# A change to a kernel

A Trainium2 kernel in Tile. Each change is traced through the code before it is run; then its result is given, and at the end why.

## The inputs

From the reference program:

~~~python
D_MODEL = 2048
BATCH = 1
SEQ = 256
DEPTH = 1
HEAD_DIM = 128
BRANCH_W = D_MODEL // 2
N_BRANCH = 3
NSA_HEADS = BRANCH_W // HEAD_DIM
NSA_KV_HEADS = NSA_HEADS // 4
NSA_GROUP = NSA_HEADS // NSA_KV_HEADS
CMP_BLOCK = 32
CMP_STRIDE = 16
SEL_BLOCK = 64
SEL_TOPK = 16
WINDOW = 512
Q_BLOCK = 128
SEL_QCHUNK = 16
SB_HEADS = BRANCH_W // HEAD_DIM
HG_DK = 128
HG_DV = 128
HG_HEADS = BRANCH_W // HG_DV
HG_CHUNK = 64
D_FF = 256 * ((8 * D_MODEL // 3 + 255) // 256)
CONV_W = 3
REL_BUCKETS = 32
REL_MAX_DIST = 128
EPS = 1e-6
NEG = -1e30
TINY = 1e-30
NSA_Q = NSA_HEADS * HEAD_DIM
NSA_KV = NSA_KV_HEADS * HEAD_DIM
NSA_GATE = 3 * NSA_HEADS
SB_W = SB_HEADS * HEAD_DIM
HG_KW = HG_HEADS * HG_DK
HG_VW = HG_HEADS * HG_DV
SPLIT_SIZES = (NSA_Q,) + (NSA_KV,) * 6 + (NSA_GATE,) + (SB_W,) * 3 + (HG_KW, HG_KW, HG_VW, HG_VW, N_BRANCH * D_MODEL)
IN_COLS = sum(SPLIT_SIZES)
N_HEADS = 4
BRANCH_WIDTH = N_HEADS * HEAD_DIM
N_BRANCHES = 4
DIFF_DIM = HEAD_DIM // 2
IDX_HEADS = 16
def setup_inputs(seed=0):
    out = dict(first_inputs(seed))
    for name, value in second_inputs(seed + 1).items():
        if name != "x":
            out[name + "_2"] = value
    return out
def setup_inputs(seed=0):
    import zlib
    import numpy as np
    out = dict(_drawn_inputs(seed))
    spreads = {}
    factors = {'norm_attn': 3.96,
     'nsa_q_gain': 8.0,
     'nsa_k_gain': 8.0,
     'cmp_pos': 8.0,
     'rel_bias': 7.347,
     'hg_norm_gain': 8.0,
     'norm_ffn': 4.158,
     'conv_b': 4.206,
     'diff_lq1_2': 64.0,
     'diff_lk1_2': 6.183,
     'diff_lq2_2': 42.048,
     'diff_lk2_2': 31.096,
     'diff_subln_w_2': 42.788,
     'norm_w_2': 3.713,
     'fox_b_f_2': 8.0}
    for name, (base, spread) in spreads.items():
        noise = np.random.default_rng([zlib.crc32(name.encode()), seed]).standard_normal(out[name].shape)
        drawn = base * np.exp(spread * noise) if base else spread * noise
        out[name] = jnp.asarray(drawn.astype(out[name].dtype))
    for name, factor in factors.items():
        out[name] = (out[name] * factor).astype(out[name].dtype)
    return out
~~~

## The kernel

This version passes the check below. Parts that the changes do not touch are left out, as marked.

~~~python
import math
import numpy as np
import concourse.bass as bass
import concourse.tile as tile
from concourse import mybir
F32 = mybir.dt.float32
F32R = mybir.dt.float32r
I32 = mybir.dt.int32
AF = mybir.ActivationFunctionType
ALU = mybir.AluOpType
AX = mybir.AxisListType
PSUM = bass.MemoryType.PSUM
T, D, P = 256, 2048, 128
KD = D // P
# ... lines 15 to 17 left out
NEG = -1e30
TINY = 1e-30
SCALE = 128.0 ** -0.5
SEGS = ((0, 128, 0), (128, 384, 1))
C1 = {"q": 0, "kc": 1024, "ks": 1536, "kw": 2048, "g": 2560, "qs": 2584, "ks_": 3608, "vs_": 4632,
# ... lines 23 to 29 stand in the diff
    big = 16 + (np.log(d / np.float32(16)) / np.float32(math.log(max_dist / 16)) * np.float32(16)).astype(np.int32)
    return np.where(n < 16, n, np.minimum(big, 31))
CST = {}
def constants():
    cols, at = [], 0
    def put(name, a):
        nonlocal at
        a = np.asarray(a, np.float32).reshape(P, -1)
        CST[name] = (at, a.shape[1])
        at += a.shape[1]
        cols.append(a)
    s, t = np.arange(P)[:, None], np.arange(P)[None, :]
    put("ident", s == t)
# ... lines 43 to 49 stand in the diff
    lev = []
    for h in (1, 2, 4, 8, 16, 32, 64):
        same = s // (2 * h) == t // (2 * h)
        lev.append(same & (s % (2 * h) < h) & (t % (2 * h) >= h))
    put("levels", np.stack(lev, 1))
    put("reset", np.broadcast_to((np.arange(T) % P != 0), (P, T)))
    sel = np.zeros((P, 4, P))
    for h in range(4):
        sel[h, h] = 1.0
# ... lines 59 to 65 stand in the diff
        hot[32, k * 384:(k + 1) * 384] = dist < 0
# ... lines 67 to 78 stand in the diff
    return c128, hot, aug
class Kern:
    def __init__(self, tc, a, taps=None):
# ... lines 82 to 87 left out
    def spawn(self, gen):
        self.bg.append(gen)
        return gen
# ... lines 91 to 102 left out
    def finish(self, *gens):
        while any(g in self.bg for g in gens):
            self.tick()
    def r4(self, shape, dt=F32, name="r4"):
        return self.p4.tile(shape, dt, name=name, tag="r4")
    def ps(self, shape, name="pa"):
        return self.pa.tile(shape, F32, name=name, tag="pa")
    def wk(self, shape, tag, dt=F32, bufs=None):
        return self.work.tile(shape, dt, name=tag, tag=tag, bufs=bufs)
    def small(self, n=8):
        return self.work.tile([P, n], F32, name="sm", tag="sm%d" % n, bufs=16)
    def act(self, out, in_, f, **kw):
        return self.nc.scalar.activation(out, in_, f, **kw)
    def split(self, H, L, src, scale=None):
        if scale is None:
            self.act(H, src, AF.Copy)
            self.nc.vector.tensor_tensor(L, src, H.bitcast(F32), op=ALU.subtract)
        else:
            self.act(H, src, AF.Copy, scale=scale)
            self.nc.vector.scalar_tensor_tensor(L, src, scale, H.bitcast(F32), op0=ALU.mult, op1=ALU.subtract)
    def logsig(self, y, x, t):
        self.act(t, x, AF.Abs)
        self.act(t, t, AF.Exp, scale=-1.0)
        self.act(t, t, AF.Ln, bias=1.0)
        self.nc.vector.scalar_tensor_tensor(y, x, 0.0, t, op0=ALU.min, op1=ALU.subtract)
    def sigmoid(self, y, x, t):
        self.logsig(y, x, t)
        self.act(y, y, AF.Exp)
    def rsqrt(self, out, ms, tmp, newton=True, eps=None):
        v = self.nc.vector
        eps = self.eps[:ms.shape[0]] if eps is None else eps
        self.act(out, ms, AF.Ln, bias=eps)
        self.act(out, out, AF.Exp, scale=-0.5)
        if newton:
            v.scalar_tensor_tensor(tmp, ms, EPS, out, op0=ALU.add, op1=ALU.mult)
            v.tensor_tensor(tmp, tmp, out, op=ALU.mult)
            v.tensor_scalar(tmp, tmp, -0.5, 1.5, op0=ALU.mult, op1=ALU.add)
            v.tensor_tensor(out, out, tmp, op=ALU.mult)
    def load_w(self, srcs, nk, width):
        raw = self.stg.tile([P, 4, 512], F32, name="raw", tag="raw", bufs=3)
# ... lines 143 to 145 left out
        H = self.stg.tile([P, 4, 512], F32R, name="wh", tag="wh", bufs=2)
        L = self.stg.tile([P, 4, 512], F32R, name="wl", tag="wl", bufs=2)
        self.split(H[:, :nk, :width], L[:, :nk, :width], raw[:, :nk, :width])
        return H, L
    def stream(self, srcs, nk, width, pieces, X, ticks=2):
        te = self.nc.tensor
        views = [(o, s.rearrange("(j p) n -> p j n", p=P)) for o, s in srcs]
        for q in range(0, nk, 4):
            m = min(4, nk - q)
            H, L = self.load_w([(o, s[:, q:q + m, :]) for o, s in views], m, width)
            for kind, off, n, out, tb, first, last in pieces:
                for j in range(m):
                    k = q + j
                    x = X(k)
                    st, sp = k == 0 and first, k == nk - 1 and last
# ... lines 161 to 172 left out
        return self.pstr.tile(shape, F32, name="st", tag="st")
    def chunk_b(self, src, nk, X, ev, ntile=4, ticks=2):
        tiles, pieces = [], []
        for i in range(0, ntile, 2):
            m = min(2, ntile - i)
            t = self.pst([P, 2, T])
            tiles.append((i, m, t))
            for u in range(m):
                pieces.append(("B", (i + u) * P, P, t[:, u, :], 0, u == 0, u == m - 1))
        self.stream([(0, src)], nk, ntile * P, pieces, X, ticks)
        for i, m, t in tiles:
            ev(i, t[:, :m, :])
    def chunk_a(self, src, nk, X, ev, width=512, ticks=2):
        tiles, pieces = [], []
        for tb in range(2):
            t = self.pst([P, 512])
            tiles.append((tb, t))
            pieces.append(("A", 0, width, t[:, :width], tb, True, True))
        self.stream([(0, src)], nk, width, pieces, X, ticks)
        for tb, t in tiles:
            ev(tb, t[:, :width])
    def ev_b(self, dst, mul=None):
        def ev(i, ps):
            m = ps.shape[1]
            rb = self.rstd_b[:, None, :].to_broadcast([P, m, T])
            if mul is None:
                self.nc.vector.tensor_tensor(dst[:, i:i + m, :], ps, rb, op=ALU.mult)
            else:
                self.nc.vector.scalar_tensor_tensor(dst[:, i:i + m, :], ps, mul, rb, op0=ALU.mult, op1=ALU.mult)
        return ev
    def ev_a(self, dst):
        def ev(tb, ps):
            self.act(dst[:, tb, :], ps, AF.Copy, scale=self.rstd_t[:, tb:tb + 1])
        return ev
    def setup(self, ctx):
        tc, nc, a = self.tc, self.nc, self.a
        E = ctx.enter_context
        self.cp = E(tc.tile_pool(name="const", bufs=1))
        self.stg = E(tc.tile_pool(name="stg", bufs=2))
        self.p4 = E(tc.tile_pool(name="p4", bufs=25))
        self.work = E(tc.tile_pool(name="work", bufs=2))
        self.pstr = E(tc.tile_pool(name="pstr", bufs=4, space=PSUM))
        self.pa = E(tc.tile_pool(name="pa", bufs=4, space=PSUM))
        self.dram = E(tc.tile_pool(name="dram", bufs=1, space=bass.MemoryType.DRAM))
        nc.scalar.preload_act_table_set("natural_log_exp_and_others")
        self.eps = self.cp.tile([P, 1], F32, name="eps")
# ... lines 219 to 255 stand in the diff
        nc.gpsimd.dma_start(out=rel[:32, 0:8], in_=a["rel_bias"])
        nc.gpsimd.dma_start(out=rel[:32, 8:20], in_=a["rel_bias_2"])
        nc.gpsimd.dma_start(out=rel[32:34, :], in_=a["aug"])
        self.vec = []
        for k, (c0, nh) in enumerate(((0, 8), (8, 12))):
            p1 = self.ps([P, 512])
            nc.tensor.matmul(p1[:nh, :384], lhsT=rel[:, c0:c0 + nh], rhs=hot[:, k * 384:(k + 1) * 384],
                             start=True, stop=True)
            vs = self.wk([P, 384], "pt", bufs=4)
            nc.vector.tensor_copy(vs[:nh], p1[:nh, :384])
# ... lines 266 to 286 stand in the diff
            src = a["conv_w"][0, j] if j < 3 else a["conv_b"][0]
            nc.gpsimd.dma_start(out=rw[:88, :], in_=src.rearrange("(j p) -> j p", p=P))
            pt = self.ps([P, 512])
            nc.tensor.transpose(pt[:, :88], rw[:88, :], self.ident[:88, :88])
            nc.vector.tensor_copy(self.cwt[:, j, :], pt[:, :88])
    def cst_tile(self, name, parts=P):
        at, w = CST[name]
        t = self.r4([P, w], name=name)
        self.nc.gpsimd.dma_start(out=t[:parts], in_=self.a["cst"][:parts, at:at + w])
        return t
    def load_bias(self, k, nh):
        v = self.vec[k]
        self.biases = []
        for h in range(0, nh, 4):
            b, r = self.r4([P, 4, T], name="bias"), self.r4([P, 4, T], name="biasr")
            src = bass.AP(tensor=v.tensor, offset=v.offset + h * 384, ap=[[1, P], [384, 4], [1, T]])
            self.nc.gpsimd.dma_start(out=r, in_=src)
            for i in range(0, 4, 2):
                pb = self.ps([P, 2, T])
                self.nc.tensor.matmul(pb.rearrange("p a t -> p (a t)"), lhsT=self.flip,
# ... lines 307 to 349 stand in the diff
        for i in range(3):
            nc.tensor.transpose(pt[:, i * P:(i + 1) * P], pr[:, i * P:(i + 1) * P], self.ident)
        o = self.wk([P, 384], "pt", bufs=4)
        self.act(o, pt[:, :384], AF.Copy)
# ... lines 354 to 358 left out
    def scores(self, q, k):
        te = self.nc.tensor
        s = self.ps([P, 512])
        te.matmul(s[:, 0:P], lhsT=q[:, 0:P], rhs=k[:, 0:P], start=True, stop=True)
        te.matmul(s[:, P:384], lhsT=q[:, P:T], rhs=k, start=True, stop=True)
        return s
# ... lines 365 to 367 left out
        for lo, hi, i in SEGS:
# ... lines 369 to 371 left out
        for lo, hi, i in SEGS:
# ... lines 373 to 379 left out
        for lo, hi, i in SEGS:
            self.nc.vector.tensor_scalar(e[:, lo:hi], e[:, lo:hi], c[:, i:i + 1], None, op0=ALU.mult)
    def head_norm(self, x, y, n, gains, newton=False):
        nc = self.nc
        for i in range(0, n, 2):
            sq = self.wk([P, 2, T], "sq", bufs=2)
            self.act(sq, x[:, i:i + 2, :], AF.Square)
            pm = self.ps([P, 512])
# ... lines 388 to 398 left out
    def nsa_prep(self, KC, NK):
        nc, v = self.nc, self.nc.vector
        gg = self.wk([P, 4], "gg", bufs=1)
# ... lines 402 to 405 left out
        for j in range(2):
            blk = self.r4([P, 32, 30], name="blk")
            pos = self.gcol["pos"] + 32 * j
            for g in range(2):
                for hf in range(2):
                    src = KC[:, 2 * j + g, hf * 16:hf * 16 + 240].rearrange("p (n l) -> p l n", l=16)
# ... lines 412 to 431 left out
            pt = self.ps([P, 512])
# ... lines 433 to 445 left out
            if j == 0:
                pk = self.ps([P, 512])
                nc.tensor.matmul(pk[:, :30], lhsT=w2, rhs=hj, start=True, stop=True)
                kc = self.wk([P, 30], "kc", bufs=1)
                sq = self.wk([P, 30], "kcs", bufs=1)
                v.tensor_copy(kc, pk[:, :30])
                self.act(sq, kc, AF.Square)
                yield
                pm = self.ps([P, 512])
# ... lines 455 to 462 stand in the diff
                    pk = self.ps([P, 4, P])
                    for h in range(4):
                        nc.tensor.matmul(pk[:, h, :], lhsT=hj[:, g * 4 + h, :], rhs=w2, start=True, stop=True)
                    self.act(self.vcmp[:, g * 4:g * 4 + 4, :], pk, AF.Copy)
            yield
    def nsa_group(self, g, Q, NK, V, G, O):
        nc, v = self.nc, self.nc.vector
# ... lines 470 to 484 stand in the diff
        v.tensor_scalar(m[:, 0, :], m[:, 0, :], -1e29, -1.0, op0=ALU.max, op1=ALU.mult)
        for tb in range(2):
            v.tensor_tensor(pc[:, tb, :, 0:15], pc[:, tb, :, 0:15], m8[0][:, tb, :, None].to_broadcast([P, 4, 15]), op=ALU.add)
        for tb in range(2):
            self.act(pc[:, tb, :, 0:15], pc[:, tb, :, 0:15], AF.Exp)
        v.tensor_reduce(m8[1], pcv, axis=AX.X, op=ALU.add)
        v.tensor_scalar(m[:, 1, :], m[:, 1, :], TINY, None, op0=ALU.max)
        v.reciprocal(m[:, 2, :], m[:, 1, :])
        gv = G.rearrange("p b (h c) -> p b h c", c=3)
        v.tensor_tensor(m8[2], m8[2], gv[:, :, g * 4:g * 4 + 4, 0], op=ALU.mult)
        for tb in range(2):
            v.tensor_tensor(pc[:, tb, :, 0:15], pc[:, tb, :, 0:15], m8[2][:, tb, :, None].to_broadcast([P, 4, 15]), op=ALU.mult)
        yield
        pt = self.ps([P, 512])
        for tb in range(2):
# ... lines 500 to 556 left out
    def hg_group(self, g, q, f, vi, go, O):
        nc, v = self.nc, self.nc.vector
        B = self.r4([P, 4, T], name="hb")
        K = self.r4([P, 4, T], name="hk")
        self.logsig(B, f, K)
        yield
        v.scalar_tensor_tensor(K, f, 0.0, K, op0=ALU.max, op1=ALU.add)
        self.act(K, K, AF.Exp, scale=-1.0)
# ... lines 565 to 568 left out
        self.logsig(go, go, self.r4([P, 4, T], name="lg"))
# ... lines 570 to 584 left out
        for li, hw in enumerate((1, 2, 4, 8, 16, 32, 64)):
            E = self.r4([P, 4, T], name="he")
            w = 2 * hw
            ev, bv, qv, kv = view(E, w), view(b, w), view(q, w), view(K, w)
# ... lines 589 to 609 left out
        E = self.r4([P, 4, T], name="he")
# ... lines 611 to 622 left out
        for h2 in range(0, 4, 2):
# ... lines 624 to 626 left out
            sq = self.wk([P, 2, T], "sq", bufs=2)
            self.act(sq, po, AF.Square)
            yield
            pm = self.ps([P, 2, T])
# ... lines 631 to 640 left out
    def qkv_b(self, w, c0, X, mul=None):
        t = self.r4([P, 4, T], name="qk")
        self.chunk_b(w[:, c0:c0 + 512], KD, X, self.ev_b(t, mul))
        return t
    def v_a(self, w, c0, X):
        t = self.r4([P, 2, 512], name="v")
        self.chunk_a(w[:, c0:c0 + 512], KD, X, self.ev_a(t))
        return t
    def o_tile(self, O, i):
# ... lines 650 to 666 stand in the diff
        o_hg, gens_hg = [None] * 4, []
        for g in range(2):
            f = self.qkv_b(w, C1["fh"] + g * 512, X)
            q = self.qkv_b(w, C1["qh"] + g * 512, X)
            vi = self.v_a(w, C1["ih"] + g * 512, X)
            go = self.qkv_b(w, C1["gh"] + g * 512, X)
            gens_hg.append(self.spawn(self.hg_group(g, q, f, vi, go, o_hg)))
        KC = self.r4([P, 4, T], name="kc")
        self.chunk_b(w[:, C1["kc"]:C1["kc"] + 512], KD, X, self.ev_b(KC))
        NK = self.r4([P, 4, T], name="nk")
        V = self.r4([P, 4, T], name="nv")
        for br, c0 in ((0, C1["ks"]), (1, C1["kw"])):
            pk, pv = self.pst([P, 2, T]), self.pst([P, 2, T])
# ... lines 680 to 685 left out
        prep = self.spawn(self.nsa_prep(KC, NK))
        G = self.wk([P, 2, 24], "ng", bufs=1)
        pg = self.pst([P, 2, 24])
        self.stream([(0, w[:, C1["g"]:C1["g"] + 24])], KD, 24, [("A", 0, 24, pg[:, tb, :], tb, tb == 0, tb == 1) for tb in range(2)], X)
        for tb in range(2):
            v.tensor_scalar(G[:, tb, :], pg[:, tb, :], self.rstd_t[:, tb:tb + 1], None, op0=ALU.mult)
        self.sigmoid(G, G, self.wk([P, 2, 24], "ngt", bufs=1))
        o_nsa, gens = [None] * 4, [prep]
        for g in range(2):
            Q = self.qkv_b(w, C1["q"] + g * 512, X)
# ... lines 696 to 702 stand in the diff
        self.strict = self.cst_tile("strict")
        for g in range(2):
            q = self.qkv_b(w, C1["qs"] + g * 512, X, SCALE)
            k = self.qkv_b(w, C1["ks_"] + g * 512, X)
            vv = self.v_a(w, C1["vs_"] + g * 512, X)
            gens_sb.append(self.spawn(self.sb_group(g, q, k, vv, o_sb)))
        self.finish(*gens)
# ... lines 710 to 749 stand in the diff
        def conv(u, y, ft):
            self.act(y, u, AF.Identity, scale=self.cwt[:, 2, ft:ft + 1], bias=self.cwt[:, 3, ft:ft + 1])
            v.scalar_tensor_tensor(y[:, 1:T], u[:, 0:T - 1], self.cwt[:, 1, ft:ft + 1], y[:, 1:T], op0=ALU.mult, op1=ALU.add)
            v.scalar_tensor_tensor(y[:, 2:T], u[:, 0:T - 2], self.cwt[:, 0, ft:ft + 1], y[:, 2:T], op0=ALU.mult, op1=ALU.add)
        def up(f0, nf):
            for c0 in range(f0, f0 + nf, 4):
                U = self.r4([P, 4, T], name="ug")
                S = self.r4([P, 4, T], name="sg")
                self.chunk_b(wu[:, c0 * P:c0 * P + 512], KD, X, self.ev_b(U))
# ... lines 759 to 762 left out
                self.chunk_b(wu[:, D_FF + c0 * P:D_FF + c0 * P + 512], KD, X, self.ev_b(U2))
                for u in range(4):
                    y = self.wk([P, T], "cv", bufs=2)
                    conv(U2[:, u, :], y, NFT + c0 + u)
                    v.tensor_tensor(S[:, u, :], S[:, u, :], y, op=ALU.mult)
                for u in range(0, 4, 2):
# ... lines 769 to 801 stand in the diff
        o = self.o_tile(Y, h // 2)
        self.split(o[:, h % 2, 0:T], o[:, h % 2, T:2 * T], t)
    def silu_gen(self, z):
        s = self.r4([P, 4, T], name="sz")
        self.sigmoid(s, z, s)
        self.nc.vector.tensor_tensor(z, z, s, op=ALU.mult)
    def dsa_index(self, IQ, ik, wi):
        nc, v = self.nc, self.nc.vector
# ... lines 810 to 821 stand in the diff
                    wc = wi[:, i, hd:hd + 1]
                    if hd == 0:
                        v.tensor_scalar(acc[:, l:hgh], r[:, l:hgh], wc, None, op0=ALU.mult)
                    else:
                        v.scalar_tensor_tensor(acc[:, l:hgh], r[:, l:hgh], wc, acc[:, l:hgh], op0=ALU.mult, op1=ALU.add)
            yield
        sc = self.r4([P, 384], name="sc")
        for l, hgh, i in SEGS:
            v.tensor_tensor(sc[:, l:hgh], acc[:, l:hgh], self.causal[:, P:T] if i == 0 else self.causal, op=ALU.add)
# ... lines 831 to 858 left out
    def fox_heads(self, q, k, vv, sz, Y, fT, cum_t):
# ... lines 860 to 862 left out
        for h2 in range(0, 4, 2):
            pb = self.ps([P, 2, T])
# ... lines 865 to 888 left out
    def diff_heads(self, q, k, vv, sz, Y, lm):
        nc, v = self.nc, self.nc.vector
        self.silu_gen(sz)
# ... lines 892 to 902 stand in the diff
                s, e = es[c]
                rs.append(self.softmax_h(s, 4 + h, e))
# ... lines 905 to 910 left out
            for lo, hi, i in SEGS:
                v.scalar_tensor_tensor(e0[:, lo:hi], e1[:, lo:hi], c1[:, i:i + 1], e0[:, lo:hi], op0=ALU.mult, op1=ALU.add)
# ... lines 913 to 917 left out
            sq = self.wk([P, 2, T], "sq", bufs=2)[:, 0, :]
            self.act(sq, po[:, :T], AF.Square)
            yield
            pm = self.ps([P, 512])
# ... lines 922 to 927 left out
    def dil_heads(self, q, k, vv, sz, Y):
        self.silu_gen(sz)
        for h in range(4):
            s = self.scores(q[:, h, :], k[:, h, :])
# ... lines 932 to 937 left out
            yield
            po = self.ps([P, 512])
# ... lines 940 to 960 stand in the diff
        nc.gpsimd.affine_select(out=self.causal, in_=self.causal, pattern=[[-1, T]], base=P, channel_multiplier=1,
                                compare_op=ALU.is_ge, fill=NEG)
        lam = self.wk([P, 4, 64], "lam", bufs=1)
        for i, nm in enumerate(("diff_lq1_2", "diff_lk1_2", "diff_lq2_2", "diff_lk2_2")):
            nc.gpsimd.dma_start(out=lam[:, i, :], in_=a[nm].to_broadcast([P, 64]))
        l4 = self.small()
        for i in range(2):
            v.tensor_tensor(lam[:, 2 * i, :], lam[:, 2 * i, :], lam[:, 2 * i + 1, :], op=ALU.mult)
            v.tensor_reduce(l4[:, i:i + 1], lam[:, 2 * i, :], axis=AX.X, op=ALU.add)
        self.act(l4[:, 2:4], l4[:, 0:2], AF.Exp)
        nlam = self.cp.tile([P, 1], F32, name="nlam")
        v.tensor_tensor(nlam, l4[:, 3:4], l4[:, 2:3], op=ALU.subtract)
        v.tensor_scalar(nlam, nlam, -0.2, None, op0=ALU.add)
        lm = self.cp.tile([P, 4], F32, name="lm")
# ... lines 975 to 979 left out
        v.tensor_scalar(lm[:, 3:4], lm[:, 3:4], EPS, TINY, op0=ALU.mult, op1=ALU.max)
        self.sub8 = self.cp.tile([P, 1], F32, name="sub8")
# ... lines 982 to 990 stand in the diff
        c0 = C2["ik"]
# ... lines 992 to 998 stand in the diff
        v.tensor_tensor(f0, pf[:4, 0, :], self.rstd_b[:4, :], op=ALU.mult)
        v.tensor_scalar(f0, f0, fb, None, op0=ALU.add)
        self.logsig(f0, f0, f1)
        v.tensor_tensor_scan(f1, self.ones[:4, :T], f0, 0.0, ALU.mult, ALU.add)
        pct = self.ps([P, 512])
        for tb in range(2):
            nc.tensor.transpose(pct[:, tb * 4:tb * 4 + 4], f1[:, tb * P:(tb + 1) * P], self.ident[:4, :4])
        cum_t = self.wk([P, 8], "cumt", bufs=1)
        v.tensor_copy(cum_t, pct[:, :8])
# ... lines 1008 to 1021 stand in the diff
            Ys.append(Y)
            if nm == "dsa":
                self.finish(idx)
                g = self.dsa_heads(q, k, vv, sz, Y)
            elif nm == "fox":
                g = self.fox_heads(q, k, vv, sz, Y, f1, cum_t)
            elif nm == "dif":
                g = self.diff_heads(q, k, vv, sz, Y, lm)
            else:
                g = self.dil_heads(q, k, vv, sz, Y)
            gens.append(self.spawn(g))
# ... lines 1033 to 1072 stand in the diff
        "diff_subln_w_2", "w_branch_2", "w_out_2", "rel_bias_2", "final_norm_w_2"]
def kernel(**inputs):
    import concourse.bacc as bacc
    from concourse.bass_utils import run_bass_kernel_spmd
    nc = bacc.Bacc("TRN2", target_bir_lowering=False, num_devices=1)
    c128, hot, aug = constants()
    arrays = {n: np.ascontiguousarray(inputs[n]) for n in _INS}
    arrays.update(cst=c128.astype(np.float32), hot=hot, aug=aug)
    aps = {n: nc.dram_tensor("in_" + n, arr.shape, mybir.dt.from_np(arr.dtype), kind="ExternalInput").ap()
# ... lines 1082 to 1087 left out
~~~

## The check

Each version is built for the chip and then run in the instruction-level simulator with its race detector on. The run must end, and the outputs must be finite and agree with the reference within bounds. A version can fail by a data race, a semaphore race, a deadlock, NaN or inf, wrong values, a read of memory that it has not written, or a refusal by the build. The simulator fills memory that was never written with NaN and refuses most reads of bytes that still belong to an earlier tile. Tile gives a tile its slot at its first write; tiles of one tag take their slots in the order in which the code first writes them, while other ready work may be reordered; a deadlock over slots is found when the kernel is built.

## Change 1, to the kernel above

~~~diff
--- before.py
+++ after.py
@@ -23,7 +23,7 @@
       "qh": 5656, "fh": 6680, "ih": 7704, "gh": 8728, "gate": 9752}
 C2 = {"z": 0, "gate": 2048, "dsa": 10240, "iq": 11776, "ik": 12800, "fox": 12880, "ff": 14416,
       "dif": 14420, "dil": 15956}
-FFN_GROUPS = ((0, 12), (12, 12), (24, 12), (36, 8))
+FFN_GROUPS = ((0, 4), (4, 8), (12, 8), (20, 8), (28, 8), (36, 8))
 def _bucket(dist, max_dist):
     n = np.maximum(dist, 0)
     d = np.maximum(n, 1).astype(np.float32)
@@ -43,7 +43,6 @@
     put("flip", s + t == P - 1)
     put("ones", np.ones((P, T)))
     put("mean", np.full((P, P), 1.0 / P))
-    put("meand", np.full((P, P), 1.0 / D))
     tq = np.arange(P)[:, None]
     strict = np.concatenate([np.arange(P)[None, :] < tq, np.arange(T)[None, :] < tq + P], 1)
     put("strict", np.where(strict, 0.0, NEG))
@@ -59,7 +58,7 @@
     put("sel", sel)
     c128 = np.concatenate(cols, 1)
     dist = 255 - np.arange(384)
-    hot = np.zeros((34, 384 * 2 + 15 * T), np.float32)
+    hot = np.zeros((34, 768), np.float32)
     for k, md in ((0, 128), (1, 2048)):
         b = _bucket(dist, md)
         hot[b, k * 384 + np.arange(384)] = 1.0
@@ -67,12 +66,6 @@
     mult = (dist <= 128).astype(int) + (dist % 4 == 0) + (dist % 16 == 0)
     lm = np.where(mult > 0, np.log(np.maximum(mult, 1)), NEG)
     hot[33, 384:768] = np.where(dist >= 0, lm, 0.0)
-    dc = np.arange(T)[None, :] - np.arange(15)[:, None] * 16 - 31
-    hc = np.zeros((34, 15, T), np.float32)
-    b = _bucket(dc, 128)
-    hc[b, np.arange(15)[:, None], np.arange(T)[None, :]] = 1.0
-    hc[32] = dc < 0
-    hot[:, 768:] = hc.reshape(34, -1)
     aug = np.zeros((2, 20), np.float32)
     aug[0] = NEG
     aug[1, 16:20] = 1.0
@@ -219,37 +212,43 @@
         nc.vector.memset(self.eps, EPS)
         self.rstd_b = self.cp.tile([P, T], F32, name="rstd_b")
         self.rstd_t = self.cp.tile([P, 2], F32, name="rstd_t")
-        xn = [[self.r4([P, 1024], name="xn") for _ in range(2)] for _ in range(2)]
-        for tb in range(2):
-            for hf in range(2):
-                nc.sync.dma_start(out=xn[tb][hf], in_=a["x"][0, tb * P:(tb + 1) * P, hf * 1024:(hf + 1) * 1024])
+        cw = CST["strict"][0]
+        self.cst = self.cp.tile([P, cw], F32, name="cst")
+        nc.scalar.dma_start(out=self.cst[:, :P], in_=a["cst"][:, :P])
+        rows0 = self.wk([P, P], "rows", bufs=2)
+        nc.scalar.dma_start(out=rows0[:KD, :], in_=a["norm_attn"][0].rearrange("(j p) -> j p", p=P))
+        xc = self.load_x(nc.sync)
+        nc.gpsimd.dma_start(out=self.cst[:, P:cw], in_=a["cst"][:, P:cw])
+        def c(name):
+            at, w = CST[name]
+            return self.cst[:, at:at + w]
+        self.ident, self.flip, self.ones, self.mean = c("ident"), c("flip"), c("ones"), c("mean")
+        self.gcol = {"na": 0}
         rows = self.wk([P, P], "rows", bufs=2)
         r = 0
-        self.gcol = {}
-        for name, src in (("na", a["norm_attn"][0].rearrange("(j p) -> j p", p=P)),
-                          ("nf", a["norm_ffn"][0].rearrange("(j p) -> j p", p=P)),
+        for name, src in (("nf", a["norm_ffn"][0].rearrange("(j p) -> j p", p=P)),
                           ("n2", a["norm_w_2"][0].rearrange("(j p) -> j p", p=P)),
                           ("qg", a["nsa_q_gain"]), ("kg", a["nsa_k_gain"][0]),
                           ("hg", a["hg_norm_gain"]), ("sub", a["diff_subln_w_2"]),
                           ("pos", a["cmp_pos"][0].rearrange("j l d -> (j l) d"))):
             n = src.shape[0]
             nc.gpsimd.dma_start(out=rows[r:r + n, :], in_=src)
-            self.gcol[name] = r
+            self.gcol[name] = KD + r
             r += n
-        nrow = r
-        cw = CST["strict"][0]
-        self.cst = self.cp.tile([P, cw], F32, name="cst")
-        nc.gpsimd.dma_start(out=self.cst, in_=a["cst"][:, :cw])
-        def c(name):
-            at, w = CST[name]
-            return self.cst[:, at:at + w]
-        self.flip = c("flip")
-        self.ident, self.ones, self.mean, self.meand = c("ident"), c("ones"), c("mean"), c("meand")
-        pt = self.ps([P, 512])
-        nc.tensor.transpose(pt[:, :nrow], rows[:nrow, :], self.ident[:nrow, :nrow])
-        self.gains = self.cp.tile([P, nrow], F32, name="gains")
-        nc.vector.tensor_copy(self.gains, pt[:, :nrow])
-        self.h = self.norm_start(xn)
+        self.gains = self.cp.tile([P, KD + r], F32, name="gains")
+        for rw, n, at in ((rows0, KD, 0), (rows, r, KD)):
+            pt = self.ps([P, 512])
+            nc.tensor.transpose(pt[:, :n], rw[:n, :], self.ident[:n, :n])
+            nc.vector.tensor_copy(self.gains[:, at:at + n], pt[:, :n])
+            if at == 0:
+                h = [None] * 8
+                for i in range(4):
+                    self.operand(xc[i], i, "na", h)
+                self.h = lambda k: h[k // 2][:, k % 2, :]
+        ss = self.small()
+        for i in range(4):
+            self.squares(xc[i], ss, i)
+        self.stats(ss)
         hot = self.r4([34, 768], name="hot")
         nc.gpsimd.dma_start(out=hot, in_=a["hot"][:, :768])
         rel = self.cp.tile([34, 20], F32, name="rel")
@@ -266,21 +265,9 @@
             vd = self.dram.tile([nh, 384], F32, name="vec%d" % k)
             nc.gpsimd.dma_start(out=vd, in_=vs[:nh])
             self.vec.append(vd)
-        self.load_bias(0, 8)
+        self.spawn(self.load_bias(0, 8))
         self.levels = self.cst_tile("levels")[:, :].rearrange("p (l t) -> p l t", l=7).bitcast(I32)
         self.reset = self.cst_tile("reset")
-        self.biasc = self.cp.tile([P, 2, 8, 15], F32, name="biasc")
-        pc = self.ps([P, 2, 15, 8])
-        for part in range(4):
-            n0 = part * 4
-            n1 = min(15, n0 + 4)
-            hc = self.r4([34, 4, T], name="hc")
-            nc.gpsimd.dma_start(out=hc[:, :n1 - n0], in_=a["hot"][:, 768 + n0 * T:768 + n1 * T].rearrange("b (n t) -> b n t", t=T))
-            for n in range(n0, n1):
-                for tb in range(2):
-                    nc.tensor.matmul(pc[:, tb, n, :], lhsT=hc[:, n - n0, tb * P:(tb + 1) * P], rhs=rel[:, 0:8],
-                                     start=True, stop=True)
-        nc.vector.tensor_copy(self.biasc, pc.rearrange("p b n h -> p b h n"))
         self.cwt = self.cp.tile([P, 4, 88], F32, name="cwt")
         for j in range(4):
             rw = self.wk([P, P], "rows", bufs=2)
@@ -307,43 +294,49 @@
                                       rhs=r[:, i:i + 2, :].rearrange("p a t -> p (a t)"), start=True, stop=True)
                 self.act(b[:, i:i + 2, :], pb, AF.Copy)
             self.biases.append(b)
+            yield
     def bias(self, h):
         return self.biases[h // 4][:, h % 4, :]
     def gain(self, name, k):
         return self.gains[:, self.gcol[name] + k:self.gcol[name] + k + 1]
-    def norm_start(self, xn):
+    def load_x(self, eng):
+        x = []
+        for i in range(4):
+            t = self.r4([P, 2, 512], name="xc")
+            eng.dma_start(out=t, in_=self.a["x"][0, :, i * 512:i * 512 + 512].rearrange("(b p) n -> p b n", p=P))
+            x.append(t)
+        return x
+    def operand(self, xc, c, gname, h):
         nc = self.nc
-        ss = self.small(4)
+        for i in range(0, 4, 2):
+            pt = self.ps([P, 2, T])
+            for u in range(2):
+                for tb in range(2):
+                    nc.tensor.transpose(pt[:, u, tb * P:(tb + 1) * P], xc[:, tb, (i + u) * P:(i + u + 1) * P], self.ident)
+            t = self.r4([P, 2, 512], F32R, name="h")
+            k = c * 4 + i
+            h[k // 2] = t
+            if gname is None:
+                self.split(t[:, :, 0:T], t[:, :, T:2 * T], pt)
+            else:
+                for u in range(2):
+                    self.split(t[:, u, 0:T], t[:, u, T:2 * T], pt[:, u, :], self.gain(gname, k + u))
+    def squares(self, xc, ss, c):
         for tb in range(2):
-            for hf in range(2):
-                j = self.r4([P, 1024], name="junk")
-                self.act(j, xn[tb][hf], AF.Square, accum_out=ss[:, tb * 2 + hf:tb * 2 + hf + 1])
-        self.xd = self.dram.tile([P, KD, T], F32, name="xd")
-        h = [self.r4([P, 2, 512], F32R, name="h") for _ in range(8)]
-        for k4 in range(0, KD, 4):
-            xt = self.r4([P, 4, T], name="xt")
-            for k2 in range(k4, k4 + 4, 2):
-                pt = self.ps([P, 2, T])
-                for u in range(2):
-                    k = k2 + u
-                    for tb in range(2):
-                        nc.tensor.transpose(pt[:, u, tb * P:(tb + 1) * P],
-                                            xn[tb][k // 8][:, (k % 8) * P:(k % 8 + 1) * P], self.ident)
-                for u in range(2):
-                    k = k2 + u
-                    self.split(h[k // 2][:, u, 0:T], h[k // 2][:, u, T:2 * T], pt[:, u, :], self.gain("na", k))
-                self.act(xt[:, k2 - k4:k2 - k4 + 2, :], pt, AF.Copy)
-            nc.gpsimd.dma_start(out=self.xd[:, k4:k4 + 4, :], in_=xt)
+            j = self.wk([P, 2, T], "sq", bufs=2)
+            self.act(j.rearrange("p a t -> p (a t)"), xc[:, tb, :], AF.Square, accum_out=ss[:, tb * 4 + c:tb * 4 + c + 1])
+    def row_rstd(self, out, ss):
         ms = self.small(2)
-        nc.vector.tensor_reduce(ms, ss.rearrange("p (a b) -> p a b", a=2), axis=AX.X, op=ALU.add)
-        nc.vector.tensor_scalar(ms, ms, 1.0 / D, None, op0=ALU.mult)
-        self.rsqrt(self.rstd_t, ms, self.small(2))
+        self.nc.vector.tensor_reduce(ms, ss.rearrange("p (b c) -> p b c", b=2), axis=AX.X, op=ALU.add)
+        self.nc.vector.tensor_scalar(ms, ms, 1.0 / D, None, op0=ALU.mult)
+        self.rsqrt(out, ms, self.small(2))
+    def stats(self, ss):
+        self.row_rstd(self.rstd_t, ss)
         pb = self.ps([P, 512])
         for tb in range(2):
-            nc.tensor.matmul(pb[:, tb * P:(tb + 1) * P], lhsT=self.rstd_t[:, tb:tb + 1].to_broadcast([P, P]),
-                             rhs=self.ident, start=True, stop=True)
-        nc.vector.tensor_copy(self.rstd_b, pb[:, :T])
-        return lambda k: h[k // 2][:, k % 2, :]
+            self.nc.tensor.matmul(pb[:, tb * P:(tb + 1) * P], lhsT=self.rstd_t[:, tb:tb + 1].to_broadcast([P, P]),
+                                  rhs=self.ident, start=True, stop=True)
+        self.nc.vector.tensor_copy(self.rstd_b, pb[:, :T])
     def transposed(self, pr, cols=384):
         nc = self.nc
         pt = self.ps([P, 512])
@@ -455,8 +448,11 @@
                 nc.tensor.matmul(pm[:, :30], lhsT=self.mean, rhs=sq, start=True, stop=True)
                 r = self.wk([P, 30], "kcr", bufs=1)
                 self.rsqrt(r, pm[:, :30], sq)
-                v.scalar_tensor_tensor(kc, kc, gg[:, 0:1], r, op0=ALU.mult, op1=ALU.mult)
-                self.kcmp = kc
+                self.kcmp = self.wk([P, 2, P], "kcp", bufs=1)
+                v.memset(self.kcmp, 0.0)
+                for g in range(2):
+                    v.scalar_tensor_tensor(self.kcmp[:, g, 0:15], kc[:, g * 15:g * 15 + 15], gg[:, 0:1],
+                                           r[:, g * 15:g * 15 + 15], op0=ALU.mult, op1=ALU.mult)
             else:
                 self.vcmp = self.r4([P, 8, P], name="vcmp")
                 for g in range(2):
@@ -470,15 +466,16 @@
         yield from self.head_norm(Q, Q, 4, lambda i: None)
         pc = self.wk([P, 2, 4, 32], "pc", bufs=2)
         v.memset(pc, 0.0)
-        sc = self.ps([P, 2, 4, 32])
-        for tb in range(2):
-            for h in range(4):
-                nc.tensor.matmul(sc[:, tb, h, 0:15], lhsT=Q[:, h, tb * P:(tb + 1) * P],
-                                 rhs=self.kcmp[:, g * 15:g * 15 + 15], start=True, stop=True)
-        yield
+        v.memset(pc[:, 0, :, 7:15], NEG)
         pcv = pc[:, :, :, 0:15]
         for tb in range(2):
-            v.tensor_tensor(pc[:, tb, :, 0:15], sc[:, tb, :, 0:15], self.biasc[:, tb, g * 4:g * 4 + 4, :], op=ALU.add)
+            sc = self.ps([P, 4, P])
+            for h in range(4):
+                nc.tensor.matmul(sc[:, h, :], lhsT=Q[:, h, tb * P:(tb + 1) * P], rhs=self.kcmp[:, g, :],
+                                 start=True, stop=True)
+            n, b0 = (15, 31) if tb else (7, P + 31)
+            v.tensor_tensor(pc[:, tb, :, 0:n], sc[:, :, 0:n], self.biases[g][:, :, b0:T:16], op=ALU.add)
+        yield
         m = self.wk([P, 3, 8], "m24", bufs=2)
         m8 = [m[:, i, :].rearrange("p (b h) -> p b h", b=2) for i in range(3)]
         v.tensor_reduce(m8[0], pcv, axis=AX.X, op=ALU.max)
@@ -650,17 +647,6 @@
         if O[i] is None:
             O[i] = self.r4([P, 2, 512], F32R, name="o")
         return O[i]
-    def new_x(self, dst, ps, old, k2, gname, h, pm):
-        nc, v = self.nc, self.nc.vector
-        v.tensor_tensor(dst, ps, old, op=ALU.add)
-        sq = self.wk([P, 2, T], "sq", bufs=2)
-        self.act(sq, dst, AF.Square)
-        h[k2 // 2] = self.r4([P, 2, 512], F32R, name="h")
-        for u in range(2):
-            self.split(h[k2 // 2][:, u, 0:T], h[k2 // 2][:, u, T:2 * T], dst[:, u, :], self.gain(gname, k2 + u))
-        for u in range(2):
-            nc.tensor.matmul(pm[:, :T], lhsT=self.meand, rhs=sq[:, u, :], start=(k2 == 0 and u == 0),
-                             stop=(k2 == KD - 2 and u == 1))
     def block1(self):
         nc, v, a = self.nc, self.nc.vector, self.a
         w, X = a["w_in"][0], self.h
@@ -696,7 +682,7 @@
             if g == 0:
                 self.finish(prep)
             gens.append(self.spawn(self.nsa_group(g, Q, NK, V, G, o_nsa)))
-        wbr, st = a["w_branch"][0], {"m": [], "o": []}
+        wbr, st = a["w_branch"][0], {"m": [], "o": [None] * 8}
         self.finish(*gens_hg)
         self.branch(st, w, C1["gate"] + 2 * D, wbr[2], o_hg, X, True, False)
         o_sb, gens_sb = [None] * 4, []
@@ -710,40 +696,48 @@
         self.branch(st, w, C1["gate"], wbr[0], o_nsa, X, False, False)
         self.finish(*gens_sb)
         M = self.branch(st, w, C1["gate"] + D, wbr[1], o_sb, X, False, True)
-        xt = [self.r4([P, 4, T], name="xt") for _ in range(4)]
+        x = self.load_x(nc.sync)
+        return x, self.residual(a["w_out"][0], KD, M, x, "nf")
+    def residual(self, w, nk, X, x, gname):
+        h, ss = [None] * 8, self.small()
         for c in range(4):
-            nc.gpsimd.dma_start(out=xt[c], in_=self.xd[:, c * 4:c * 4 + 4, :])
-        h = [None] * 8
-        pm = self.ps([P, 512])
-        for c in range(4):
-            def ev(i, ps, c=c):
-                d = xt[c][:, i:i + 2, :]
-                self.new_x(d, ps, d, c * 4 + i, "nf", h, pm)
-            self.chunk_b(a["w_out"][0][:, c * 512:c * 512 + 512], KD, M, ev)
-        self.rsqrt(self.rstd_b, pm[:, :T], self.wk([P, T], "nt", bufs=1))
-        return xt, lambda k: h[k // 2][:, k % 2, :]
+            def ev(tb, ps, c=c):
+                d = x[c][:, tb, :]
+                self.nc.vector.tensor_tensor(d, ps, d, op=ALU.add)
+            self.chunk_a(w[:, c * 512:c * 512 + 512], nk, X, ev)
+            if gname:
+                self.operand(x[c], c, gname, h)
+                self.squares(x[c], ss, c)
+        if gname:
+            self.stats(ss)
+        return lambda k: h[k // 2][:, k % 2, :]
     def branch(self, st, w, gate0, wb, ob, X, first, last):
         v = self.nc.vector
         for c in range(4):
-            G = self.r4([P, 4, T], name="gate")
-            self.chunk_b(w[:, gate0 + c * 512:gate0 + c * 512 + 512], KD, X, self.ev_b(G))
-            self.sigmoid(G, G, self.r4([P, 4, T], name="gt"))
+            G, L = self.r4([P, 2, 512], name="gate"), self.r4([P, 2, 512], name="gl")
+            def evg(tb, ps):
+                r = self.rstd_t[:, tb:tb + 1]
+                self.act(L[:, tb, :], ps, AF.Abs, scale=r)
+                v.tensor_scalar(G[:, tb, :], ps, r, 0.0, op0=ALU.mult, op1=ALU.min)
+            self.chunk_a(w[:, gate0 + c * 512:gate0 + c * 512 + 512], KD, X, evg)
+            self.act(L, L, AF.Exp, scale=-1.0)
+            self.act(L, L, AF.Ln, bias=1.0)
+            v.tensor_tensor(G, G, L, op=ALU.subtract)
+            self.act(G, G, AF.Exp)
             if first:
-                st["m"].append(self.r4([P, 4, T], name="merged"))
+                st["m"].append(self.r4([P, 2, 512], name="merged"))
             M = st["m"][c]
-            def ev(i, ps):
+            def ev(tb, ps):
                 if first:
-                    v.tensor_tensor(M[:, i:i + 2, :], ps, G[:, i:i + 2, :], op=ALU.mult)
+                    v.tensor_tensor(M[:, tb, :], ps, G[:, tb, :], op=ALU.mult)
                     return
-                v.tensor_tensor(G[:, i:i + 2, :], ps, G[:, i:i + 2, :], op=ALU.mult)
-                v.tensor_tensor(M[:, i:i + 2, :], M[:, i:i + 2, :], G[:, i:i + 2, :], op=ALU.add)
-                if last:
-                    t = self.r4([P, 2, 512], F32R, name="mh")
-                    self.split(t[:, :, 0:T], t[:, :, T:2 * T], M[:, i:i + 2, :])
-                    st["o"].append(t)
-            self.chunk_b(wb[:, c * 512:c * 512 + 512], wb.shape[0] // P, lambda k: ob[k // 2][:, k % 2, :], ev)
+                v.tensor_tensor(G[:, tb, :], ps, G[:, tb, :], op=ALU.mult)
+                v.tensor_tensor(M[:, tb, :], M[:, tb, :], G[:, tb, :], op=ALU.add)
+            self.chunk_a(wb[:, c * 512:c * 512 + 512], wb.shape[0] // P, lambda k: ob[k // 2][:, k % 2, :], ev)
+            if last:
+                self.operand(M, c, None, st["o"])
         return lambda k: st["o"][k // 2][:, k % 2, :]
-    def ffn(self, xt, X):
+    def ffn(self, x, X):
         nc, v, a = self.nc, self.nc.vector, self.a
         wu, wd = a["w_up"][0], a["w_down"][0]
         gt = {}
@@ -769,33 +763,17 @@
                     t = self.r4([P, 2, 512], F32R, name="g")
                     self.split(t[:, :, 0:T], t[:, :, T:2 * T], S[:, u:u + 2, :])
                     gt[(c0 + u) // 2] = t
-        h = [None] * 8
-        pm = [None]
         def down(f0, nf, last):
-            if last:
-                pm[0] = self.ps([P, 512])
-            for c in range(4):
-                def ev(i, ps, c=c):
-                    d = xt[c][:, i:i + 2, :]
-                    if last:
-                        self.new_x(d, ps, d, c * 4 + i, "n2", h, pm[0])
-                    else:
-                        v.tensor_tensor(d, ps, d, op=ALU.add)
-                self.chunk_b(wd[f0 * P:(f0 + nf) * P, c * 512:c * 512 + 512], nf,
-                             lambda k: gt[(f0 + k) // 2][:, (f0 + k) % 2, :], ev)
+            return self.residual(wd[f0 * P:(f0 + nf) * P, :], nf, lambda k: gt[(f0 + k) // 2][:, (f0 + k) % 2, :], x,
+                                 "n2" if last else None)
+        b2 = self.spawn(self.load_bias(1, 12))
         for i, (f0, nf) in enumerate(FFN_GROUPS):
             up(f0, nf)
             if i:
                 down(*FFN_GROUPS[i - 1], False)
         nc.scalar.preload_act_table_set("natural_log_exp_and_others")
-        down(*FFN_GROUPS[-1], True)
-        self.rsqrt(self.rstd_b, pm[0][:, :T], self.wk([P, T], "nt", bufs=1))
-        pt = self.ps([P, 512])
-        for tb in range(2):
-            nc.tensor.matmul(pt[:, tb:tb + 1], lhsT=self.rstd_b[0:1, tb * P:(tb + 1) * P], rhs=self.ones[0:1, 0:1],
-                             start=True, stop=True)
-        v.tensor_copy(self.rstd_t, pt[:, :2])
-        return lambda k: h[k // 2][:, k % 2, :]
+        self.finish(b2)
+        return down(*FFN_GROUPS[-1], True)
     def y_out(self, po, sz, Y, h):
         t = self.wk([P, T], "yt", bufs=2)
         self.nc.vector.tensor_tensor(t, po, sz[:, h, :], op=ALU.mult)
@@ -810,12 +788,8 @@
         acc = self.r4([P, 384], name="acc")
         for m in range(8):
             for half in range(2):
-                lo = half * 64
                 hd = 2 * m + half
-                s = self.ps([P, 512])
-                qq, kk = IQ[m // 4][lo:lo + 64, m % 4, :], ik[lo:lo + 64, :]
-                nc.tensor.matmul(s[:, 0:P], lhsT=qq[:, 0:P], rhs=kk[:, 0:P], start=True, stop=True)
-                nc.tensor.matmul(s[:, P:384], lhsT=qq[:, P:T], rhs=kk, start=True, stop=True)
+                s = self.scores(IQ[m // 4][:, m % 4, :], ik[:, half, :])
                 r = self.wk([P, 384], "p", bufs=6)
                 self.act(r, s[:, :384], AF.Relu)
                 for l, hgh, i in SEGS:
@@ -892,11 +866,7 @@
         for h in range(4):
             es, rs = [], []
             for c in range(2):
-                lo = c * 64
-                s = self.ps([P, 512])
-                qq, kk = q[lo:lo + 64, h, :], k[lo:lo + 64, h, :]
-                nc.tensor.matmul(s[:, 0:P], lhsT=qq[:, 0:P], rhs=kk[:, 0:P], start=True, stop=True)
-                nc.tensor.matmul(s[:, P:384], lhsT=qq[:, P:T], rhs=kk, start=True, stop=True)
+                s = self.scores(q[:, h, :], k[c][:, h, :])
                 es.append((s, self.wk([P, 384], "p", bufs=6)))
             yield
             for c in range(2):
@@ -940,21 +910,9 @@
             self.pv(po, pT, vv[:, 0, h * P:(h + 1) * P], vv[:, 1, h * P:(h + 1) * P])
             self.y_out(po[:, :T], sz, Y, h)
             yield
-    def natural(self, xt, xd):
-        nc = self.nc
-        for c in range(4):
-            t = self.r4([P, 2, 512], name="xnat")
-            for tb in range(2):
-                pt = self.ps([P, 512])
-                for u in range(4):
-                    nc.tensor.transpose(pt[:, u * P:(u + 1) * P], xt[c][:, u, tb * P:(tb + 1) * P], self.ident)
-                self.act(t[:, tb, :], pt, AF.Copy)
-            nc.gpsimd.dma_start(out=xd[:, :, c * 512:c * 512 + 512].rearrange("b p n -> p b n"), in_=t)
-            yield
-    def block2(self, xt, X):
+    def block2(self, x, X):
         nc, v, a = self.nc, self.nc.vector, self.a
         w = a["w_in_2"][0]
-        self.load_bias(1, 12)
         self.sel = self.cst_tile("sel", 4)[:4, :].rearrange("p (h t) -> p h t", h=4)
         self.causal = self.cp.tile([P, T], F32, name="causal")
         v.memset(self.causal, 0.0)
@@ -982,9 +940,11 @@
         v.tensor_scalar(self.sub8, self.gain("sub", 0), 0.8, None, op0=ALU.mult)
         fb = self.cp.tile([4, 1], F32, name="fb")
         nc.gpsimd.dma_start(out=fb, in_=a["fox_b_f_2"].rearrange("a h -> h a"))
-        xd = self.dram.tile([2, P, D], F32, name="xnd")
-        self.spawn(self.natural(xt, xd))
-        ik = self.wk([P, T], "ik", bufs=1)
+        xd = [self.dram.tile([P, 2, 512], F32, name="xd%d" % i) for i in range(4)]
+        for i in range(4):
+            nc.gpsimd.dma_start(out=xd[i], in_=x[i])
+        ik = self.wk([P, 2, T], "ik", bufs=1)
+        nc.gpsimd.memset(ik, 0.0)
         wi = self.wk([P, 2, 16], "wi", bufs=1)
         fT = self.wk([4, 2, T], "ft", bufs=1)
         pk, pf, pw = self.pst([P, 2, T]), self.pst([P, 2, T]), self.pst([P, 2, 16])
@@ -992,7 +952,9 @@
         self.stream([(0, w[:, c0:c0 + 64]), (64, w[:, c0:c0 + 80]), (144, w[:, C2["ff"]:C2["ff"] + 4])], KD, 148,
                     [("B", 0, P, pk[:, 0, :], 0, True, True), ("B", 144, 4, pf[:4, 0, :], 0, True, True),
                      ("A", 128, 16, pw[:, 0, :], 0, True, False), ("A", 128, 16, pw[:, 1, :], 1, False, True)], X)
-        v.tensor_tensor(ik, pk[:, 0, :], self.rstd_b, op=ALU.mult)
+        for i in range(2):
+            hf = slice(i * 64, i * 64 + 64)
+            v.tensor_tensor(ik[hf, i, :], pk[hf, 0, :], self.rstd_b[hf, :], op=ALU.mult)
         for tb in range(2):
             v.tensor_scalar(wi[:, tb, :], pw[:, tb, :], self.rstd_t[:, tb:tb + 1], 1.0 / 32.0, op0=ALU.mult, op1=ALU.mult)
         f0, f1 = fT[:, 0, :], fT[:, 1, :]
@@ -1008,14 +970,25 @@
         IQ = [self.qkv_b(w, C2["iq"] + i * 512, X) for i in range(2)]
         idx = self.spawn(self.dsa_index(IQ, ik, wi))
         Ys, gens = [], []
-        wbr, st = a["w_branch_2"][0], {"m": [], "o": []}
+        wbr, st = a["w_branch_2"][0], {"m": [], "o": [None] * 8}
         def merge(b):
             self.finish(gens[b])
             return self.branch(st, w, C2["gate"] + b * D, wbr[b], Ys[b], X, b == 0, b == 3)
         for b, nm in enumerate(("dsa", "fox", "dif", "dil")):
             o = C2[nm]
             q = self.qkv_b(w, o, X, 0.125 if nm == "dif" else SCALE)
-            k = self.qkv_b(w, o + 512, X)
+            if nm == "dif":
+                k = [self.r4([P, 4, T], name="kz") for _ in range(2)]
+                for i in range(2):
+                    nc.gpsimd.memset(k[i], 0.0)
+                def ev(i, ps, k=k):
+                    for u in range(2):
+                        hf = slice(u * 64, u * 64 + 64)
+                        v.tensor_tensor(k[u][hf, i:i + 2, :], ps[hf], self.rstd_b[hf, None, :].to_broadcast([64, 2, T]),
+                                        op=ALU.mult)
+                self.chunk_b(w[:, o + 512:o + 1024], KD, X, ev)
+            else:
+                k = self.qkv_b(w, o + 512, X)
             vv = self.v_a(w, o + 1024, X)
             sz = self.qkv_b(w, C2["z"] + b * 512, X)
             Y = [None] * 2
@@ -1033,40 +1006,37 @@
             if b:
                 merge(b - 1)
         M = merge(3)
-        xn = [[self.r4([P, 1024], name="xn") for _ in range(2)] for _ in range(2)]
-        for tb in range(2):
-            for hf in range(2):
-                nc.gpsimd.dma_start(out=xn[tb][hf], in_=xd[tb, :, hf * 1024:(hf + 1) * 1024])
-        gb = [self.r4([P, 1024], name="gb") for _ in range(2)]
-        for i in range(2):
-            nc.gpsimd.dma_start(out=gb[i], in_=a["final_norm_w_2"][None, i * 1024:(i + 1) * 1024].to_broadcast([P, 1024]))
+        gb = []
+        for i in range(4):
+            x[i] = self.r4([P, 2, 512], name="xc")
+            nc.sync.dma_start(out=x[i], in_=xd[i])
+            if i % 2 == 0:
+                gb.append(self.r4([P, 1024], name="gb"))
+                nc.sync.dma_start(out=gb[-1], in_=a["final_norm_w_2"][None, i * 512:i * 512 + 1024].to_broadcast([P, 1024]))
         ss = self.small()
         for c in range(4):
             def ev(tb, ps, c=c):
-                d = xn[tb][c // 2][:, (c % 2) * 512:(c % 2) * 512 + 512]
+                d = x[c][:, tb, :]
                 v.tensor_tensor(d, ps, d, op=ALU.add)
-                j = self.r4([P, 1024], name="junk")
-                self.act(j[:, :512], d, AF.Square, accum_out=ss[:, tb * 4 + c:tb * 4 + c + 1])
+                j = self.wk([P, 2, T], "sq", bufs=2).rearrange("p a t -> p (a t)")
+                self.act(j, d, AF.Square, accum_out=ss[:, tb * 4 + c:tb * 4 + c + 1])
+                v.tensor_tensor(d, d, gb[c // 2][:, (c % 2) * 512:(c % 2) * 512 + 512], op=ALU.mult)
             self.chunk_a(a["w_out_2"][0][:, c * 512:c * 512 + 512], KD, M, ev)
-        ms = self.small(2)
         r = self.small(2)
-        for tb in range(2):
-            v.tensor_reduce(ms[:, tb:tb + 1], ss[:, tb * 4:tb * 4 + 4], axis=AX.X, op=ALU.add)
-        v.tensor_scalar(ms, ms, 1.0 / D, None, op0=ALU.mult)
-        self.rsqrt(r, ms, self.small(2))
-        for tb in range(2):
-            for hf in range(2):
-                d = xn[tb][hf]
-                v.scalar_tensor_tensor(d, d, r[:, tb:tb + 1], gb[hf], op0=ALU.mult, op1=ALU.mult)
-                nc.sync.dma_start(out=a["out"][0, tb * P:(tb + 1) * P, hf * 1024:(hf + 1) * 1024], in_=d)
+        self.row_rstd(r, ss)
+        for c in range(4):
+            self.act(x[c][:, 0, :], x[c][:, 0, :], AF.Copy, scale=r[:, 0:1])
+            v.tensor_scalar(x[c][:, 1, :], x[c][:, 1, :], r[:, 1:2], None, op0=ALU.mult)
+            (nc.sync if c % 2 else nc.scalar).dma_start(
+                out=a["out"][0, :, c * 512:c * 512 + 512].rearrange("(b p) n -> p b n", p=P), in_=x[c])
 def build(tc, a, taps=None):
     from contextlib import ExitStack
     with ExitStack() as ctx:
         K = Kern(tc, a, taps)
         K.setup(ctx)
-        xt, X = K.block1()
-        X = K.ffn(xt, X)
-        K.block2(xt, X)
+        x, X = K.block1()
+        X = K.ffn(x, X)
+        K.block2(x, X)
 _INS = ["x", "norm_attn", "w_in", "nsa_q_gain", "nsa_k_gain", "cmp_pos", "cmp_w1", "cmp_w2", "rel_bias",
         "hg_norm_gain", "w_branch", "w_out", "norm_ffn", "w_up", "conv_w", "conv_b", "w_down",
         "norm_w_2", "w_in_2", "fox_b_f_2", "diff_lq1_2", "diff_lk1_2", "diff_lq2_2", "diff_lk2_2",
~~~

### Trace

1. The hunks in order.
- `FFN_GROUPS` becomes six groups. `meand` and the compressed-bias part of `hot` go.
- Setup: constants in two loads, `rows0` and `rows`, tiles `xc`, `operand`, `squares`, `stats`. `load_bias` becomes a generator and `biasc` goes.
- `norm_start` and `new_x` give way to `load_x`, `operand`, `row_rstd`, `residual`.
- `kcmp` is `[P, 2, P]`, zero padded. `nsa_group` takes its bias from `self.biases`.
- `branch`, `ffn` and the residuals use token-major `chunk_a`; `x` is `[P, 2, 512]` times four.
- `dsa_index` and `diff_heads` use zero-padded keys (`ik`, `kz`). `natural` goes, DRAM tiles `xd0..3` come, and the final norm is rewritten.

2. Constants: is each column still where it is read? The put order is ident, flip, ones, mean, strict, so ident is columns 0 to 127 and `cw` ends after mean. The two DMAs write `[:, :P]` and `[:, P:cw]`, the whole tile. `hot` is `[34, 768]` and only `[:, :768]` is read. Closed.

3. Gains: `gcol["na"] = 0` and the rest start at `KD + r`. The old loop put na in rows 0 to 15 and the rest after it, so every column number is unchanged. `gains[:, 0:16]` is copied before `operand(..., "na", h)` reads it, and the rest in the second trip. "rows" has two buffers and two live tiles. Closed.

4. `operand`, c=0, i=0: four transposes fill `pt[:, u, tb*128...]`, one 2 KiB bank; k=0, `h[0]`. c=3, i=2: k=14, `h[7]`. Each `h` tile gets both u halves, H in 0:256 and L in 256:512, all 512 columns. Could ScalarE and VectorE collide on the bank of `pt`? `split` reads it on both, but Tile orders same-bank pairs, and L also needs H. Closed.

5. Statistics: `squares` writes `ss[:, tb*4+c]` for tb 0..1 and c 0..3, all eight columns, before `row_rstd` reduces `(b c)` by c. `stats` writes `rstd_t`, then `rstd_b` through ident. In `residual` with `gname` None, `ss` is created but never written or read, so it takes no slot.

6. Bias generator: is `self.biases` filled before `self.biases[g]`? It is spawned first in setup, and its two yields are ticked in the streams for `fh`, `qh` and the rest, long before `nsa_group`. The tick body is left out, but only this generator is in `bg` during the first `qkv_b`. In `ffn` the second run replaces the list after block1 has finished its generators, and `finish(b2)` precedes block2. Both DRAM vectors have distinct names. Closed.

7. Compressed bias: the flip gives b[p, h, t] = vec[127-p+t], so distance = 128+p-t. Block n wants query-16n-31. For tb=1, query 128+p gives t = 31+16n; `31:256:16` has 15 elements, the last 255. For tb=0, t = 159+16n; `159:256:16` gives 7, the last 255. For n of 7 or more the distance is at most 127-143, negative, and those columns hold NEG from the added memset. Bucket limit 128 (k=0) matches, and row 33 of `hot` is zero there. The fully masked row: max -1e30 is clamped to -1e29, exp(-9e29) = 0, sum floored at TINY. The values agree.

8. `sc` is `[P, 4, P]`, one bank, fully written by four 128-wide matmuls; padding columns of `kcmp` are zeroed first. Finite and written.

9. `branch`: `evg` computes min(r·x, 0) and |r·x|; then ln(1+exp(-|x|)) is subtracted and exp taken, the sigmoid. Both tb halves of `G` and `L` are written before the whole-tile activations. `operand(M, c, None, st["o"])` fills `st["o"][2c]` and `[2c+1]`, eight entries in all. Correct.

10. FFN: groups cover 4+8·5 = 44 blocks. r4 slots in the middle of `up`, last chunk: x 4, X 8, previous g 4, current g 2, U, S, U2 3, bias 3 = 24 of 25. Once U and U2 are dead, S and two new g give 8+4+4+2+3+1+2 = 24. The old groups of 12 gave 8+4+6+4+3 = 25, so there is more room. `biasr` adds one only in the early group of 2 g tiles. The last `down`: x 4, g 4, new h 8, bias 3, with old h dead after `up`. Whether lines 759 to 762 take another r4 tile is not printed; one slot remains.

11. Block1's last branch: X 8, merged 4, o_sb 4, G and L 2, first two h: 20; at c=3: 8+1+6+4+2+2 = 23. The residual: M 8, x 4, h up to 8 = 20. Fits.

12. Block2 slots with the additional `kz` tile: in `merge(1)`, while `diff_heads` is ticked, X 8, merged 4, Ys[1] 2, q, two k, vv, sz 5, Y 2, G and L 2 make 23. Of the three bias tiles, heads 4+h and presumably 8+h remain in use and the first has served the finished dsa, so 2, total 25 of 25. `sz`'s temporary dies before Y is written. `finish(gens[1])` ends fox, so its tiles and `sel` are free. This fits with none over. At the b=2 loads, fox has had all eight `merge(0)` streams of ticks.

13. Padded keys: `pk` columns 0:64 and 64:128 both hold the index key, because `w[:, c0:c0 + 80]` sits at offset 64. `ik[hf, i]` keeps the one half, the memset the other, so the 128-row product equals the 64-row one. `kz` likewise, `ps[hf]` `[64, 2, T]` against a broadcast of the same shape; starts 0 and 64 are equal across inputs, so the Trainium skill's warning on inputs starting in different quadrants does not apply.

14. Is `x` safe across block2? `xd%d` has four names, stored before reload; Tile orders the DRAM accesses. The final `ev` squares `d` before multiplying by `gb[c//2]`; gb loads at i=0 and i=2 cover columns 0:1024 and 1024:2048. The scale by r and the store match `(b p) n`. Closed.

15. SBUF outside r4: `ik` +1 KiB, `kcp` +1 KiB, `nt` -1 KiB, `biasc` -960 B, `meand` -512 B, `sm4` gone. It shrinks.

16. No fault follows from the printed lines. The riskiest new access is the `kz` pair, which brings r4 to 25 of 25 in `merge(1)`, closed by `self.finish(gens[b])` and the lazy Y tiles. The forecast is a pass, with a slot deadlock as the residual risk.

Verdict before the run: it passes the check (chance of passing: 80 in 100).

### Result

The version passed the check.

## Why change 1 passed

A near version deadlocked:

~~~text
DeadlockException: Deadlock detected!
Tile g_11063 (needed by I-11064, InstActivation from kernel.py::108) is waiting for a slot of tag 'r4' of pool 'p4' (bufs=25); all of that tag's slots are held by bias_8672, bias_8681, bias_8744, g_10090, g_10093, g_10575, g_10578, g_11060, g_9120, g_9123, g_9605, g_9608, h_8137, h_8147, h_8285, h_8295, h_8433, h_8443, h_8581, h_8591, sg_10582, xc_7999, xc_8001, xc_8003, xc_8005.
Tile st_11552 (needed by I-11560, InstMatmult from kernel.py::161) is waiting for a slot of tag 'st' (without tag= or offset=, a tile's tag is its name) of pool 'pstr' (bufs=4); all of that tag's slots are held by st_11068, st_11069, st_11305, st_11306.
[cut]
~~~

From that version to this one:

~~~diff
--- before.py
+++ after.py
@@ -24,5 +24,5 @@
 C2 = {"z": 0, "gate": 2048, "dsa": 10240, "iq": 11776, "ik": 12800, "fox": 12880, "ff": 14416,
       "dif": 14420, "dil": 15956}
-FFN_GROUPS = ((0, 12), (12, 12), (24, 12), (36, 8))
+FFN_GROUPS = ((0, 4), (4, 8), (12, 8), (20, 8), (28, 8), (36, 8))
 def _bucket(dist, max_dist):
     n = np.maximum(dist, 0)
~~~

The deciding spot is the r4 pool, 25 slots, while `up` runs beside the previous group's unused `g` tiles. The change spawns `b2 = self.spawn(self.load_bias(1, 12))` before the loop, so three bias tiles now live through the whole FFN, on top of four `xc` and eight `h`. That leaves ten slots.

The near version has the groups of 12. Its message lists exactly 25 holders: 3 bias, 4 `xc`, 8 `h`, 1 `sg` and 9 `g`. Six `g` belong to the first group, two to the second group's first chunk, and `g_11060` is the second chunk's first. `g_11063` is the 26th. The six cannot be freed, since `down(*FFN_GROUPS[i - 1], False)` comes in the code after `up(f0, nf)` and its `st` tiles take their slots behind those of `up`, which hold all four until `ev_b` can write them to r4 tiles that come behind `g_11063`; `S` cannot, since the second split still reads it. The waiting `st_11552` is part of the same stall.

`FFN_GROUPS = ((0, 4), (4, 8), (12, 8), (20, 8), (28, 8), (36, 8))` caps the pending group at four `g`. The same point then needs 3 + 4 + 8 + 4 + 2 + 1 + 2 = 24. The deciding rule comes from the message and the stated check: a tile waits at its first write until a slot of its tag is released. The kernel before the change kept groups of 12 safely because it loaded the second biases only in `block2`.

The trace in hindsight. The forecast was right. Step 10 decided it: its 24 of 25 for `S` and two new `g` is the count at which the near version needed 26. Step 13 says "columns" of `pk` where the two copies of the index key stand in its partitions 0:64 and 64:128, as `pk[hf, 0, :]` shows. Its 25 for the old groups holds for the kernel without FFN-time biases; with three of them the same sum is 28, which the step did not state. Step 16 ranked the `kz` pair in `merge(1)` as riskiest, whereas the near run stalled in the FFN. Steps 6 and 10 rested on the left-out tick body and lines 759 to 762, and step 12 on a presumed `8+h`; the pass settles that the slots suffice in the build. Behaviour on a chip was not run.

To carry over. When a load is moved earlier so that its tiles live through a loop, add those tiles to that loop's peak slot count of the tag, including the previous group's outputs that are consumed only after the current group is produced.
